# A change to a kernel

A Trainium2 kernel in raw Bass. Each change is traced through the code before it is run; then its result is given, and at the end why.

## The inputs

From the reference program:

~~~python
D_MODEL = 1024
BATCH = 1
SEQ = 512
DEPTH = 2
HEAD_DIM = 64
NSA_HEADS = 4
NSA_KV_HEADS = 1
CMP_LEN = 32
CMP_STRIDE = 16
CMP_HIDDEN = 128
SEL_BLOCK = 64
SEL_TOP = 16
NSA_WINDOW = 512
MLA_HEADS = 4
MLA_Q_RANK = 256
MLA_KV_RANK = 128
MLA_NOPE = 64
MLA_ROPE = 32
MLA_V = 64
ROPE_THETA = 10000.0
SWA_HEADS = 8
SWA_KV_HEADS = 1
SWA_WINDOW = 128
REL_BUCKETS = 32
REL_MAX_DIST = 512
N_BIAS_HEADS = NSA_HEADS + SWA_HEADS
Q_BLOCK = 128
NORM_EPS = 1e-6
NEG = -1e30
BIG = 1e9
W_A = NSA_HEADS * HEAD_DIM
W_B = MLA_HEADS * MLA_V
W_C = SWA_HEADS * HEAD_DIM
D_MIX = W_A + W_B + W_C
A_Q = NSA_HEADS * HEAD_DIM
A_KV = 6 * NSA_KV_HEADS * HEAD_DIM
A_GATE = 3 * NSA_HEADS
B_CQ = MLA_Q_RANK
B_CKV = MLA_KV_RANK
B_KR = MLA_ROPE
C_Q = SWA_HEADS * HEAD_DIM
C_KV = 2 * SWA_KV_HEADS * HEAD_DIM
IN_SIZES = (A_Q, A_KV, A_GATE, B_CQ, B_CKV, B_KR, C_Q, C_KV, D_MIX)
D_IN = A_Q + A_KV + A_GATE + B_CQ + B_CKV + B_KR + C_Q + C_KV + D_MIX
D_MIX_2 = D_MODEL
D_POOL = D_MIX_2 // 2
def setup_inputs(seed=0):
    out = dict(first_inputs(seed))
    for name, value in second_inputs(seed + 1).items():
        if name != "x":
            out[name + "_2"] = value
    return out
def setup_inputs(seed=0):
    import zlib
    import numpy as np
    out = dict(_drawn_inputs(seed))
    spreads = {}
    factors = {'swa_sinks': 4.89, 'pool_scale_2': 8.0, 'hgrn_norm_g_2': 8.0}
    for name, (base, spread) in spreads.items():
        noise = np.random.default_rng([zlib.crc32(name.encode()), seed]).standard_normal(out[name].shape)
        drawn = base * np.exp(spread * noise) if base else spread * noise
        out[name] = __import__('jax').numpy.asarray(drawn.astype(out[name].dtype))
    for name, factor in factors.items():
        out[name] = (out[name] * factor).astype(out[name].dtype)
    return out
~~~

## The kernel

This version passes the check below. Parts that the changes do not touch are left out, as marked.

~~~python
import math
from contextlib import ExitStack
import numpy as np
import concourse.bass as bass
from concourse import mybir
ALU = mybir.AluOpType
ACT = mybir.ActivationFunctionType
AX_X = mybir.AxisListType.X
F32 = mybir.dt.float32
F32R = mybir.dt.float32r
P = 128
T = 512
D = 1024
DC = D // P
NT = T // P
DEPTH = 2
HD = 64
A_HEADS, B_HEADS, C_HEADS = 4, 4, 8
CMP_LEN, CMP_STRIDE = 32, 16
NCMP = T // CMP_STRIDE - 1
ROPE = 32
# ... lines 22 to 27 left out
FF = ((8 * D // 3 + 127) // 128) * 128
FC = FF // P
KH = FC // 2
ALPHA = (2.0 * DEPTH) ** 0.25
HH = 4
POOL_WINDOWS = (2, 4, 8, 16)
PADT = max(POOL_WINDOWS)
(C_QA, C_KSLC, C_KWIN, C_V, C_CMP, C_CQ, C_CKV, C_KR, C_QC, C_KC, C_GATE, C_Z, N_IN) = (
    0, 2, 3, 4, 5, 6, 8, 9, 10, 14, 15, 16, 24)
D_U, D_Q, D_F, D_V, D_G, N_IN2 = 0, 4, 8, 12, 16, 20
S_GPRE, S_GPOST, S_QN, S_KVN, S_SINK, S_PE = 0, 8, 16, 18, 19, 27
S_UQ = S_PE + CMP_LEN
# ... lines 40 to 44 left out
Q_LNG, Q_LNB, Q_PS, Q_HG, Q_LB, Q_FIRST, Q_NOTFIRST, Q_PW = 0, 24, 48, 52, 53, 61, 62, 63
N_S2 = Q_PW + HH * P
# ... lines 47 to 52 left out
RAW_RING = 4
HL_RING = 2
# ... lines 55 to 64 stand in the diff
        self.base, at = {}, 0
        for name, n in phases:
# ... lines 67 to 76 stand in the diff
        sp.dma_start(self.raw[:, u, 0:w], src[bass.ds(layer * self.n[name] + i, 1)].rearrange("o p k -> (o p) k")
                     ).then_inc(self.w_loaded[u], 16)
    def start(self, sp):
        for u in range(RAW_RING):
            self.fetch(sp, self.names[0], 0, u, u)
def load_weights(sp, st, l, name):
    n, base = st.n[name], st.base[name]
    with sp.Fori(1, n // UNROLL) as j:
        for u in range(UNROLL):
            sp.wait_ge(st.w_split, l * st.per_layer + base + j * UNROLL + u + 1)
            st.fetch(sp, name, l, j * UNROLL + u, u)
    after = st.names.index(name) + 1
    nxt, layer = (st.names[after], l) if after < len(st.names) else (st.names[0], l * -1 + (DEPTH - 1))
# ... lines 90 to 133 stand in the diff
        count[0] += 1
        ins.then_inc(sem, 1)
        eng.wait_ge(sem, count[0])
    return link
class Kit:
    def __init__(self, nc, ctx, dram):
        self.nc, self.sem_ctx, self.d = nc, ctx, dram
        self.groups = {}
# ... lines 142 to 149 left out
    def sems(self, tag, names):
        if tag not in self.groups:
            g, nums = {}, []
            for n in names:
                g[n] = self.sem_ctx.enter_context(self.nc.semaphore(f"{tag}_{n}"))
                nums.append(g[n].num)
            runs = []
            for n in sorted(nums):
                if runs and runs[-1].stop == n:
                    runs[-1] = range(runs[-1].start, n + 1)
                else:
                    runs.append(range(n, n + 1))
            self.groups[tag] = (g, runs)
        return self.groups[tag][0]
# ... lines 164 to 173 stand in the diff
    with ExitStack() as ctx:
        def sb(name, shape):
            return ctx.enter_context(nc.sbuf_tensor(name, shape, F32))
# ... lines 177 to 184 left out
        block = ctx.enter_context(nc.Block())
        @block.sync
        def _(sp):
            for dst, src in ((rel, "rel"), (hot, "hot"), (msk, "msk"), (kit.k1, "k1")):
                sp.dma_start(dst[:], d[src]).then_inc(s["loaded"], 16)
            sp.dma_start(kit.x[:], d["x"]).then_inc(s["x_loaded"], 16)
            kit.stream.start(sp)
            sp.wait_ge(s["vec_made"], 2)
            sp.dma_start(d["scratch"], vec[:]).then_inc(s["stored"], 16)
            sp.wait_ge(s["stored"], 16)
            src = d["scratch"]
            sp.dma_start(ha[:], bass.AP(src.tensor, src.offset, [[1, P], [2 * T, A_HEADS], [1, 896]])
                         ).then_inc(s["read_a"], 16)
            sp.dma_start(hc[:], bass.AP(src.tensor, src.offset + A_HEADS * 2 * T + 256,
                                        [[1, P], [2 * T, C_HEADS], [1, 256]])).then_inc(s["read_c"], 16)
# ... lines 200 to 205 stand in the diff
                          ).then_inc(s["vec_mm"], 1)
            ex = kit.k1[:, K_EX:K_EX + P]
            pe.wait_ge(s["read_a"], 16)
            for h in range(A_HEADS):
                pe.matmul(bank[2 + h % 2][:], ex, ha[:, h, 0:T], start=True, stop=True).then_inc(s["turned"], 1)
                for n in range(NT):
                    at = 415 - P * n
                    mm = pe.matmul(bank[4 + h % 2][:, n * 32:n * 32 + NCMP], ex,
# ... lines 214 to 241 left out
                              .rearrange("p (a b) -> p a b", a=2)).then_inc(s["kept"], 1)
# ... lines 243 to 249 stand in the diff
        s = kit.sems("in1", DENSE + ("small", "sq_made", "sq_summed", "ln_made", "rstd_made", "hn_made", "xhi_made",
                                     "xlo_made"))
        block = ctx.enter_context(nc.Block())
        @block.sync
        def _(sp):
            load_weights(sp, st, l, "w_in")
        @block.scalar
        def _(a):
# ... lines 258 to 267 left out
            for c in range(DC):
                a.wait_ge(s["hn_made"], c + 1)
                a.activation(kit.xh[:, c, :], hn[:, c, :], ACT.Copy).then_inc(s["xhi_made"], 1)
# ... lines 271 to 277 stand in the diff
        @block.vector
        def _(v):
            v.wait_ge(s["small"], 32)
            v.wait_ge(s["rstd_made"], 1)
            for c in range(DC):
                v.scalar_tensor_tensor(hn[:, c, :], kit.x[:, c, :], kit.s1[:, S_GPRE + c:S_GPRE + c + 1], rs[:, 1, :],
                                       ALU.mult, ALU.mult).then_inc(s["hn_made"], 1)
                if c >= 1:
                    v.wait_ge(s["xhi_made"], c)
                    v.tensor_tensor(kit.xl[:, c - 1, :], hn[:, c - 1, :], kit.xh[:, c - 1, :].bitcast(F32), ALU.subtract
                                    ).then_inc(s["xlo_made"], 1)
# ... lines 289 to 304 stand in the diff
def phase_prepare(kit):
    nc, bank, proj, s1, k1 = kit.nc, kit.bank, kit.proj, kit.s1, kit.k1
    with ExitStack() as ctx:
        def sb(name, shape):
            return ctx.enter_context(nc.sbuf_tensor(name, shape, F32))
# ... lines 310 to 320 left out
        block = ctx.enter_context(nc.Block())
# ... lines 322 to 461 left out
        def _(g):
            kit.clear(g, "in1")
# ... lines 464 to 490 left out
def phase_attention(kit):
    nc, bank, proj = kit.nc, kit.bank, kit.proj
# ... lines 493 to 506 left out
    with ExitStack() as ctx:
        def sb(name, shape):
            return ctx.enter_context(nc.sbuf_tensor(name, shape, F32))
        lg = sb("lg", [P, L_RING, T])
        pt = sb("pt", [P, PT_RING, T])
# ... lines 512 to 518 left out
        SB, TB, OB, XB = bank[0:2], bank[2:4], bank[4:6], bank[6:8]
        ident = kit.k1[:, K_ID:K_ID + P]
        block = ctx.enter_context(nc.Block())
# ... lines 522 to 603 left out
                    v.tensor_tensor_reduce(lg[:, i % L_RING, 0:u["width"]], SB[i % 2][:, 0:u["width"]], bias(u), -1.0,
                                           start, ALU.add, ALU.min, negm[:, i:i + 1]).then_inc(s["logits"], 1)
# ... lines 606 to 653 left out
        def _(a):
            for i in range(NU + TURN_LAG):
                if i < NU:
# ... lines 657 to 661 left out
                    if u["kind"] == "swa":
                        a.activation(es[:, i:i + 1], kit.s1[:, S_SINK + u["h"]:S_SINK + u["h"] + 1], ACT.Exp,
                                     bias=negm[:, i:i + 1]).then_inc(s["sinks"], 1)
# ... lines 665 to 672 left out
        def _(g):
            kit.clear(g, "prep")
# ... lines 675 to 681 stand in the diff
        s = kit.sems("out1", OUT1_SEMS)
        block = ctx.enter_context(nc.Block())
        mixed = kit.proj[:, C_Z:C_Z + DC, :]
        @block.sync
        def _(sp):
            load_weights(sp, st, l, "w_out")
        @block.scalar
        def _(a):
            for c in range(DC):
                a.activation(kit.xh[:, c, :], mixed[:, c, :], ACT.Copy).then_inc(s["mhi_made"], 1)
# ... lines 692 to 698 stand in the diff
            for c in range(DC):
                if c >= 2:
                    a.wait_ge(s["sq_summed"], c - 1)
# ... lines 702 to 707 left out
        def _(v):
            for c in range(DC):
# ... lines 710 to 716 stand in the diff
                                       ALU.mult, ALU.mult).then_inc(s["scaled"], 1)
            for c in range(DC):
                v.wait_ge(s["scaled"], c + 1)
# ... lines 720 to 728 stand in the diff
                          ).then_inc(s["sq_summed"], 1)
        @block.gpsimd
        def _(g):
            kit.clear(g, "att")
def phase_leave(kit, tags):
    st = kit.stream
    with kit.nc.Block() as block:
        @block.sync
        def _(sp):
            wait_stream_end(sp, st)
    with kit.nc.Block() as block:
        @block.gpsimd
# ... lines 741 to 801 stand in the diff
                    g.tensor_tensor(hm[:, f, :], sg[:, f, :], ub[:, f, :], ALU.mult).then_inc(s["h_made"], 1)
                    g.wait_ge(s["hhi_made"], j * 2 + f + 1)
                    at = bass.ds(j * 2 + f, 1)
                    g.tensor_tensor(hl[:, at, :].rearrange("p o t -> p (o t)"), hm[:, f, :],
                                    hh[:, at, :].rearrange("p o t -> p (o t)").bitcast(F32), ALU.subtract
# ... lines 807 to 827 stand in the diff
        @block.gpsimd
        def _(g):
# ... lines 830 to 897 stand in the diff
            load_weights(sp, st, l, "w_in_2")
# ... lines 899 to 919 stand in the diff
    W = HH * T
    with ExitStack() as ctx:
        def sb(name, shape):
            return ctx.enter_context(nc.sbuf_tensor(name, shape, F32))
        bb = sb("bb", [P, W])
# ... lines 925 to 939 stand in the diff
                             "lev_mm", "acc_made", "at_made", "v_turned", "v_kept", "qe_exp", "qe_made", "kd_made",
# ... lines 941 to 946 left out
        LNLB, LNOM, DIF = 3, 4, 5
# ... lines 948 to 950 left out
        block = ctx.enter_context(nc.Block())
# ... lines 952 to 1094 left out
                v.tensor_tensor(xl_, el_, kl_, ALU.mult).then_inc(s["x_made"], 1)
                v.tensor_tensor(xr_, er_, qr_, ALU.mult).then_inc(s["x_made"], 1)
# ... lines 1097 to 1138 left out
        def _(pe):
# ... lines 1140 to 1187 left out
            for n in range(NT):
                if n >= 1:
                    pe.wait_ge(s["st_made"], 1 if n == 1 else 1 + HH * (n - 1))
                for h in range(HH):
                    out = bank[n][:, h * P:(h + 1) * P]
                    mm = pe.matmul(out, vrow[:, n, h, :], at[:, n, h, :], start=True, stop=n == 0)
                    if n:
                        mm = pe.matmul(out, sta[:, n - 1, h, :], q[:, cols(h, n)], start=False, stop=True)
# ... lines 1196 to 1201 left out
            for c in range(HH):
                if c >= 2:
                    pe.wait_ge(s["hi_made"], c - 1)
                pe.matmul(bank[4 + c % 2][:], kit.s2[:, Q_PW + c * P:Q_PW + (c + 1) * P], p2[:, D_U + c, :],
                          start=True, stop=True).then_inc(s["p_mm"], 1)
# ... lines 1207 to 1214 stand in the diff
                u = p2[:, D_U + i, :]
                link(g.tensor_tensor(pl[:, 0, PADT + 1:], u[:, 1:], u[:, :T - 1], ALU.add))
# ... lines 1217 to 1221 left out
                link(g.tensor_scalar(m[:, PADT:], m[:, PADT:], 1.0 / w, None, ALU.mult))
# ... lines 1223 to 1237 stand in the diff
    with ctx:
        kit = Kit(nc, ctx, dram)
        def sb(c, name, shape, dt=F32):
            return c.enter_context(nc.sbuf_tensor(name, shape, dt))
        kit.bank = [ctx.enter_context(nc.psum_tensor(f"bank{i}", [P, T], F32)) for i in range(8)]
        kit.x = sb(ctx, "x", [P, DC, T])
        kit.xh = sb(ctx, "xh", [P, DC, T], F32R)
        kit.xl = sb(ctx, "xl", [P, DC, T], F32R)
        kit.ones = sb(ctx, "ones", [P, P])
        kit.eps = sb(ctx, "eps", [P, 2])
        with ExitStack() as c1:
# ... lines 1249 to 1257 left out
            kit.sems("out1", OUT1_SEMS)
# ... lines 1259 to 1275 left out
                phase_out1(kit, l)
# ... lines 1277 to 1308 stand in the diff
    r = lambda a, n: np.arange(a, a + n)
    pad = lambda n: np.full(n, -1)
    kv = [r(o[1] + i * HD, HD) for i in range(6)]
    kr = r(o[5], ROPE)
# ... lines 1313 to 1362 left out
def tiles(w, kp=DC):
# ... lines 1364 to 1366 left out
def by_partition(v):
    return v.reshape(v.shape[0], -1, P).transpose(0, 2, 1)
def layouts(i):
    k1, k2, hot, msk, flags = shape_constants()
    L = DEPTH
    w_in = np.concatenate([i["w_in"], np.zeros((L, D, 1), np.float32)], axis=2)[:, :, in_columns()]
# ... lines 1373 to 1376 left out
    s1 = np.concatenate([
        by_partition(i["norm_pre"]), by_partition(i["norm_post"]), by_partition(i["mla_q_norm"]),
        by_partition(i["mla_kv_norm"]), np.broadcast_to(i["swa_sinks"][:, None, :], (L, P, C_HEADS)), pe, uq,
# ... lines 1380 to 1389 stand in the diff
        u = tiles(i[f"ffn{k}_up_2"]).reshape(L, FC, 1, P, DC * P)
        return np.concatenate([g, u], axis=2).reshape(-1, P, DC * P)
# ... lines 1392 to 1394 left out
        "w_in_2": tiles(i["w_in_2"]), "w_out_2": tiles(i["w_out_2"]), "up1": up(1), "up2": up(2),
        "down1": tiles(i["ffn1_down_2"], KH), "down2": tiles(i["ffn2_down_2"], KH),
    }
def program(nc, arrays, stop=None):
    dram = {}
    for name, a in arrays.items():
        dram[name] = nc.dram_tensor(f"in_{name}", a.shape, F32, kind="ExternalInput").ap()
    dram["scratch"] = nc.dram_tensor("bias_by_distance", (A_HEADS + C_HEADS, 2 * T), F32, kind="Internal").ap()
    dram["out"] = nc.dram_tensor("out", (P, DC, T), F32, kind="ExternalOutput").ap()
# ... lines 1404 to 1413 left out
~~~

## The check

Each version is built for the chip and then run in the instruction-level simulator with its race detector on. The run must end, and the outputs must be finite and agree with the reference within bounds. A version can fail by a data race, a semaphore race, a deadlock, NaN or inf, wrong values, a read of memory that it has not written, or a refusal by the build. The simulator fills memory that was never written with NaN and refuses most reads of bytes that still belong to an earlier tile. The race detector takes semaphore waits and drains, with what follows from them, as order. Queue order serves between TensorE's matmuls and transposes, except in the row-tile case below; on another engine it does not order a compute instruction's write after an earlier compute instruction's read, whatever the distance. It also counts as data races, when nothing orders them, two engines on one PSUM bank and 32-partition quadrant, reads included; two matmuls from different row tiles of one tiling mode into one bank and quadrant; and two Pool instructions in which different Q7 cores both read or both write the same 16 partitions, the cores being counted from each operand's start partition. A wait on an engine's compute instruction covers its earlier compute instructions. Most reads of SBUF or PSUM bytes last written under another tensor's name are refused, padding included.

## Change 1, to the kernel above

~~~diff
--- before.py
+++ after.py
@@ -55,10 +55,11 @@
 UNROLL = 4
 class Stream:
     def __init__(self, nc, ctx, tag, phases, dram, width):
-        self.nc = nc
+        self.nc, self.tag, self.width = nc, tag, width
         self.raw = ctx.enter_context(nc.sbuf_tensor(f"{tag}_raw", [P, RAW_RING, width], F32))
         self.w_loaded = [ctx.enter_context(nc.semaphore(f"{tag}_w_loaded{u}")) for u in range(RAW_RING)]
-        self.w_split = ctx.enter_context(nc.semaphore(f"{tag}_w_split"))
+        self.hi_made, self.w_split, self.mm_done = (ctx.enter_context(nc.semaphore(f"{tag}_{x}"))
+                                                    for x in ("hi_made", "w_split", "mm_done"))
         self.dram = dram
         self.n = dict(phases)
         self.names = [name for name, _ in phases]
@@ -67,10 +68,13 @@
             self.base[name] = at
             at += n
         self.per_layer = at
-    def loaded_after(self, l, j):
-        return (l * (self.per_layer // RAW_RING) + j + 1) * 16
+    def allocate_parts(self, ctx, tag=""):
+        self.hi = ctx.enter_context(self.nc.sbuf_tensor(f"{self.tag}{tag}_hi", [P, HL_RING, self.width], F32R))
+        self.lo = ctx.enter_context(self.nc.sbuf_tensor(f"{self.tag}{tag}_lo", [P, HL_RING, self.width], F32R))
     def split_after(self, l, i):
         return l * self.per_layer + i + 1 + RAW_RING
+    def done_after(self, l, i):
+        return l * self.per_layer + i + 1 + HL_RING
     def fetch(self, sp, name, layer, i, u):
         src = self.dram[name]
         w = src.shape[2]
@@ -90,44 +94,60 @@
     for u in range(UNROLL):
         sp.wait_ge(st.w_split, l * st.per_layer + base + n + u + 1)
         st.fetch(sp, nxt, layer, u, u)
-class Parts:
-    def __init__(self, nc, ctx, tag, kp):
-        self.kp = kp
-        self.hi = ctx.enter_context(nc.sbuf_tensor(f"{tag}_hi", [P, HL_RING, kp * P], F32R))
-        self.lo = ctx.enter_context(nc.sbuf_tensor(f"{tag}_lo", [P, HL_RING, kp * P], F32R))
-def split_weights(v, st, pt, sems, l, name, first=0, last=None):
-    hi_made, mm_done = sems["hi_made"], sems["mm_done"]
-    base, w = st.base[name], pt.kp * P
-    last = st.n[name] if last is None else last
-    with v.Fori(first // UNROLL, last // UNROLL) as j:
+def split_tile(v, st, l, i, j, u, w):
+    g, r = l * st.per_layer + i + j * UNROLL + u, (i + u) % RAW_RING
+    h = (i + u) % HL_RING
+    first = (i + u) // RAW_RING * RAW_RING
+    v.wait_ge(st.w_loaded[r], (l * (st.per_layer // RAW_RING) + first // RAW_RING + j + 1) * 16)
+    v.wait_ge(st.mm_done, g + 1)
+    v.tensor_copy(st.hi[:, h, 0:w], st.raw[:, r, 0:w]).then_inc(st.hi_made, 1)
+    v.wait_ge(st.hi_made, g + 1)
+    v.tensor_tensor(st.lo[:, h, 0:w], st.raw[:, r, 0:w], st.hi[:, h, 0:w].bitcast(F32), ALU.subtract
+                    ).then_inc(st.w_split, 1)
+def split_weights(v, st, l, name, first, kp, kp_next):
+    n, at = st.n[name], st.base[name] + first
+    with v.Fori(0, n // UNROLL - 1) as j:
         for u in range(UNROLL):
-            s = u % HL_RING
-            v.wait_ge(st.w_loaded[u], st.loaded_after(l, base // RAW_RING + j))
-            v.wait_ge(mm_done, j * UNROLL + u + 1)
-            v.tensor_copy(pt.hi[:, s, :], st.raw[:, u, 0:w]).then_inc(hi_made, 1)
-            v.wait_ge(hi_made, j * UNROLL + u + 1)
-            v.tensor_tensor(pt.lo[:, s, :], st.raw[:, u, 0:w], pt.hi[:, s, :].bitcast(F32), ALU.subtract
-                            ).then_inc(st.w_split, 1)
-def dense_products(pe, st, pt, sems, l, name, xh, xl, banks, pieces=1, first=0, last=None):
-    mm_done, out_taken = sems["mm_done"], sems["out_taken"]
-    per = UNROLL // pieces
+            split_tile(v, st, l, at, j, u, kp * P)
+    for u in range(UNROLL):
+        split_tile(v, st, l, at + n - UNROLL, 0, u, (kp if u < UNROLL - first else kp_next) * P)
+def three_products(pe, st, out, slot, k, xh, xl, kx, start, stop, low=None):
+    wh = st.hi[:, slot, k * P:(k + 1) * P]
+    wl = st.lo[:, slot, k * P:(k + 1) * P]
+    if low in (None, False):
+        pe.matmul(out[:], wh, xh[:, kx, :], start=start, stop=False)
+        pe.matmul(out[:], wl, xh[:, kx, :], start=False, stop=False)
+    if low in (None, True):
+        return pe.matmul(out[:], wh, xl[:, kx, :], start=False, stop=stop)
+def dense_tile(pe, st, out_taken, l, name, kp, xh, xl, banks, pieces, j, u):
     base = st.base[name]
-    last = st.n[name] if last is None else last
-    with pe.Fori(first // UNROLL, last // UNROLL) as j:
+    out, h = banks[(u // pieces) % len(banks)], u % pieces
+    pe.wait_ge(st.w_split, st.split_after(l, base + j * UNROLL + u))
+    if h == 0:
+        pe.wait_ge(out_taken, j * (UNROLL // pieces) + u // pieces + 1)
+    for k in range(kp):
+        kx = h * kp + k
+        mm = three_products(pe, st, out, u % HL_RING, k, xh, xl, kx, kx == 0, kx == pieces * kp - 1)
+    mm.then_inc(st.mm_done, 1)
+def dense_products(pe, st, out_taken, l, name, kp, xh, xl, banks, pieces=1, first=0):
+    with pe.Fori(first // UNROLL, st.n[name] // UNROLL) as j:
         for u in range(UNROLL):
-            out = banks[(u // pieces) % len(banks)]
-            h = u % pieces
-            pe.wait_ge(st.w_split, st.split_after(l, base + j * UNROLL + u))
-            if h == 0:
-                pe.wait_ge(out_taken, j * per + u // pieces + 1)
-            for k in range(pt.kp):
-                wh = pt.hi[:, u % HL_RING, k * P:(k + 1) * P]
-                wl = pt.lo[:, u % HL_RING, k * P:(k + 1) * P]
-                kx = h * pt.kp + k
-                pe.matmul(out[:], wh, xh[:, kx, :], start=kx == 0, stop=False)
-                pe.matmul(out[:], wh, xl[:, kx, :], start=False, stop=False)
-                mm = pe.matmul(out[:], wl, xh[:, kx, :], start=False, stop=kx == pieces * pt.kp - 1)
-            mm.then_inc(mm_done, 1)
+            dense_tile(pe, st, out_taken, l, name, kp, xh, xl, banks, pieces, j, u)
+def dense_on_arrival(pe, st, s, l, name, kp, xh, xl, banks):
+    base = st.base[name]
+    pe.wait_ge(st.w_split, st.split_after(l, base + 1))
+    pe.wait_ge(s["out_taken"], 2)
+    for k in range(kp):
+        pe.wait_ge(s["xhi_made"], k + 1)
+        for u in range(2):
+            three_products(pe, st, banks[u], u, k, xh, xl, k, k == 0, k == kp - 1, low=False)
+        pe.wait_ge(s["xlo_made"], k + 1)
+        for u in range(2):
+            mm = three_products(pe, st, banks[u], u, k, xh, xl, k, k == 0, k == kp - 1, low=True)
+            if k == kp - 1:
+                mm.then_inc(st.mm_done, 1)
+    for u in range(2, UNROLL):
+        dense_tile(pe, st, s["out_taken"], l, name, kp, xh, xl, banks, 1, 0, u)
 def linker(eng, sem):
     count = [0]
     def link(ins):
@@ -164,10 +184,10 @@
     def clear(self, pool, tag):
         for run in self.groups[tag][1]:
             pool.sem_clear(run)
-DENSE = ("hi_made", "mm_done", "out_taken")
+DENSE = ("out_taken",)
 OUT1_SEMS = DENSE + ("mhi_made", "mlo_made", "sq_made", "sq_summed", "ln_made", "rstd_made", "scaled", "x_made")
-LN_SEMS = DENSE + ("alpha", "r_made", "summed", "mean_made", "cent_made", "sq_made", "sq_summed", "ln_made",
-                   "rstd_made", "norm_made", "x_made", "xhi_made", "xlo_made")
+LN_SEMS = DENSE + ("alpha", "small", "c0_mm", "c0_made", "shifted", "sum_made", "sqsum_made", "sq_made", "sum_mm",
+                   "sqsum_mm", "mean_made", "meansq_made", "var_made", "ln_made", "rstd_made")
 def phase_start(kit):
     nc, d = kit.nc, kit.d
     bank = kit.bank
@@ -200,6 +220,7 @@
             sp.wait_ge(s["x_loaded"], 16)
         @block.tensor
         def _(pe):
+            pe.sem_inc(kit.stream.mm_done, HL_RING)
             pe.wait_ge(s["loaded"], 64)
             for i in range(2):
                 pe.matmul(bank[i][0:A_HEADS + C_HEADS, :], rel[:], hot[:, i * T:(i + 1) * T], start=True, stop=True
@@ -243,7 +264,8 @@
 def phase_project1(kit, l):
     nc, d, bank = kit.nc, kit.d, kit.bank
     with ExitStack() as ctx:
-        st, pt = kit.stream, Parts(nc, ctx, "in1", DC)
+        st = kit.stream
+        st.allocate_parts(ctx, "in")
         hn = kit.proj[:, C_Z:C_Z + DC, :]
         sq = ctx.enter_context(nc.sbuf_tensor("sq1", [P, 2, T], F32))
         rs = ctx.enter_context(nc.sbuf_tensor("rs1", [P, 2, T], F32))
@@ -271,7 +293,7 @@
             a.sem_inc(s["out_taken"], 2)
             with a.Fori(0, N_IN // UNROLL) as j:
                 for u in range(UNROLL):
-                    a.wait_ge(s["mm_done"], j * UNROLL + u + 1 + HL_RING)
+                    a.wait_ge(st.mm_done, st.done_after(l, st.base["w_in"] + j * UNROLL + u))
                     a.activation(kit.proj[:, bass.ds(j * UNROLL + u, 1), :].rearrange("p o t -> p (o t)"), bank[u % 2][:],
                                  ACT.Copy).then_inc(s["out_taken"], 1)
             a.wait_ge(s["small"], 32)
@@ -289,16 +311,15 @@
             v.wait_ge(s["xhi_made"], DC)
             v.tensor_tensor(kit.xl[:, DC - 1, :], hn[:, DC - 1, :], kit.xh[:, DC - 1, :].bitcast(F32), ALU.subtract
                             ).then_inc(s["xlo_made"], 1)
-            split_weights(v, st, pt, s, l, "w_in")
+            split_weights(v, st, l, "w_in", 0, DC, DC)
         @block.tensor
         def _(pe):
             for c in range(DC):
                 pe.wait_ge(s["sq_made"], c + 1)
                 pe.matmul(bank[2][:], kit.ones[:], sq[:, c % 2, :], start=c == 0, stop=c == DC - 1
                           ).then_inc(s["sq_summed"], 1)
-            pe.sem_inc(s["mm_done"], HL_RING)
             pe.wait_ge(s["xlo_made"], DC)
-            dense_products(pe, st, pt, s, l, "w_in", kit.xh, kit.xl, bank[0:2])
+            dense_products(pe, st, s["out_taken"], l, "w_in", DC, kit.xh, kit.xl, bank[0:2])
         @block.gpsimd
         def _(g):
             kit.clear(g, "out1")
@@ -675,7 +696,8 @@
 def phase_out1(kit, l):
     nc, d, bank = kit.nc, kit.d, kit.bank
     with ExitStack() as ctx:
-        st, pt = kit.stream, Parts(nc, ctx, "out1", DC)
+        st = kit.stream
+        st.allocate_parts(ctx, "out")
         y = ctx.enter_context(nc.sbuf_tensor("y1", [P, DC, T], F32))
         sq = ctx.enter_context(nc.sbuf_tensor("sq3", [P, 2, T], F32))
         rs = ctx.enter_context(nc.sbuf_tensor("rs3", [P, 2, T], F32))
@@ -692,7 +714,7 @@
             a.sem_inc(s["out_taken"], 2)
             with a.Fori(0, DC // UNROLL) as j:
                 for u in range(UNROLL):
-                    a.wait_ge(s["mm_done"], j * UNROLL + u + 1 + HL_RING)
+                    a.wait_ge(st.mm_done, st.done_after(l, st.base["w_out"] + j * UNROLL + u))
                     a.activation(y[:, bass.ds(j * UNROLL + u, 1), :].rearrange("p o t -> p (o t)"), bank[u % 2][:],
                                  ACT.Copy).then_inc(s["out_taken"], 1)
             a.wait_ge(s["out_taken"], 2 + DC)
@@ -710,7 +732,7 @@
                 v.wait_ge(s["mhi_made"], c + 1)
                 v.tensor_tensor(kit.xl[:, c, :], mixed[:, c, :], kit.xh[:, c, :].bitcast(F32), ALU.subtract
                                 ).then_inc(s["mlo_made"], 1)
-            split_weights(v, st, pt, s, l, "w_out")
+            split_weights(v, st, l, "w_out", 0, DC, DC)
             v.wait_ge(s["rstd_made"], 1)
             for c in range(DC):
                 v.scalar_tensor_tensor(y[:, c, :], y[:, c, :], kit.s1[:, S_GPOST + c:S_GPOST + c + 1], rs[:, 1, :],
@@ -720,9 +742,8 @@
                 v.tensor_tensor(kit.x[:, c, :], kit.x[:, c, :], y[:, c, :], ALU.add).then_inc(s["x_made"], 1)
         @block.tensor
         def _(pe):
-            pe.sem_inc(s["mm_done"], HL_RING)
             pe.wait_ge(s["mlo_made"], DC)
-            dense_products(pe, st, pt, s, l, "w_out", kit.xh, kit.xl, bank[0:2])
+            dense_products(pe, st, s["out_taken"], l, "w_out", DC, kit.xh, kit.xl, bank[0:2])
             for c in range(DC):
                 pe.wait_ge(s["sq_made"], c + 1)
                 pe.matmul(bank[2][:], kit.ones[:], sq[:, c % 2, :], start=c == 0, stop=c == DC - 1
@@ -741,61 +762,82 @@
         def _(g):
             for tag in tags:
                 kit.clear(g, tag)
-            for sem in st.w_loaded + [st.w_split]:
+            for sem in st.w_loaded + [st.hi_made, st.w_split, st.mm_done]:
                 g.sem_clear(sem)
 def wait_stream_end(sp, st):
     for u in range(RAW_RING):
         sp.wait_ge(st.w_loaded[u], (DEPTH * st.per_layer // RAW_RING + 1) * 16)
-def phase_split_x(kit):
-    nc, d = kit.nc, kit.d
-    s = kit.sems("split", ("hi_made", "lo_made", "loaded"))
+MEAN, RSTD = 0, 1
+def phase_enter2(kit):
+    nc, d, st = kit.nc, kit.d, kit.stream
+    s = kit.sems("enter2", ("loaded", "set"))
     with nc.Block() as block:
         @block.sync
         def _(sp):
+            st.start(sp)
+            sp.dma_start(kit.s2[:], d["s2"][0]).then_inc(s["loaded"], 16)
             sp.dma_start(kit.k2[:], d["k2"]).then_inc(s["loaded"], 16)
-            kit.stream.start(sp)
-            sp.wait_ge(s["loaded"], 16)
-        @block.scalar
-        def _(a):
-            for c in range(DC):
-                a.activation(kit.xh[:, c, :], kit.x[:, c, :], ACT.Copy).then_inc(s["hi_made"], 1)
+            sp.wait_ge(s["loaded"], 32)
+        @block.tensor
+        def _(pe):
+            pe.sem_inc(st.mm_done, HL_RING)
         @block.vector
         def _(v):
-            v.sem_inc(kit.stream.w_split, RAW_RING)
-            for c in range(DC):
-                v.wait_ge(s["hi_made"], c + 1)
-                v.tensor_tensor(kit.xl[:, c, :], kit.x[:, c, :], kit.xh[:, c, :].bitcast(F32), ALU.subtract
-                                ).then_inc(s["lo_made"], 1)
-def phase_ffn_up(kit, l, tag, hh, hl):
+            v.sem_inc(st.w_split, RAW_RING)
+            v.memset(kit.ln[:, MEAN, :], 0.0).then_inc(s["set"], 1)
+            v.memset(kit.ln[:, RSTD, :], 1.0).then_inc(s["set"], 1)
+            for u in range(HL_RING):
+                split_tile(v, st, 0, 0, 0, u, DC * P)
+APPLY_SEMS = ("cent_made", "norm_made", "x_made", "xhi_made", "xlo_made")
+def apply_vector(v, kit, s, which):
+    x, g = kit.x, Q_LNG + which * DC
+    for c in range(DC):
+        v.tensor_tensor(x[:, c, :], x[:, c, :], kit.ln[:, MEAN, :], ALU.subtract).then_inc(s["cent_made"], 1)
+        v.wait_ge(s["cent_made"], c + 1)
+        v.scalar_tensor_tensor(x[:, c, :], x[:, c, :], kit.s2[:, g + c:g + c + 1], kit.ln[:, RSTD, :], ALU.mult, ALU.mult
+                               ).then_inc(s["norm_made"], 1)
+def apply_scalar(a, kit, s, which):
+    x, b = kit.x, Q_LNB + which * DC
+    for c in range(DC):
+        a.wait_ge(s["norm_made"], c + 1)
+        off = kit.s2[:, b + c:b + c + 1]
+        a.activation(kit.xh[:, c, :], x[:, c, :], ACT.Identity, bias=off).then_inc(s["xhi_made"], 1)
+        a.activation(x[:, c, :], x[:, c, :], ACT.Identity, bias=off).then_inc(s["x_made"], 1)
+def apply_gpsimd(g, kit, s):
+    for c in range(DC):
+        g.wait_ge(s["x_made"], c + 1)
+        g.tensor_tensor(kit.xl[:, c, :], kit.x[:, c, :], kit.xh[:, c, :].bitcast(F32), ALU.subtract
+                        ).then_inc(s["xlo_made"], 1)
+def phase_ffn_up(kit, l, tag, hh, hl, which):
     nc, d, bank = kit.nc, kit.d, kit.bank
-    n = 2 * FC
+    n, base = 2 * FC, kit.stream.base[tag]
     with ExitStack() as ctx:
-        st, pt = kit.stream, Parts(nc, ctx, tag, DC)
+        st = kit.stream
         sg = ctx.enter_context(nc.sbuf_tensor(f"{tag}_sg", [P, 2, T], F32))
         ub = ctx.enter_context(nc.sbuf_tensor(f"{tag}_ub", [P, 2, T], F32))
         hm = ctx.enter_context(nc.sbuf_tensor(f"{tag}_hm", [P, 2, T], F32))
-        s = kit.sems("up", DENSE + ("small", "h_made", "hhi_made", "hlo_made"))
+        s = kit.sems("up", DENSE + APPLY_SEMS + ("h_made", "hhi_made", "hlo_made"))
         block = ctx.enter_context(nc.Block())
         @block.sync
         def _(sp):
             load_weights(sp, st, l, tag)
         @block.scalar
         def _(a):
-            a.dma_start(kit.s2[:], d["s2"][bass.ds(l, 1)].rearrange("o p k -> (o p) k")).then_inc(s["small"], 16)
             a.sem_inc(s["out_taken"], 2)
+            apply_scalar(a, kit, s, which)
             with a.Fori(0, n // UNROLL) as j:
                 for f in range(2):
-                    a.wait_ge(s["mm_done"], j * UNROLL + 2 * f + 1 + HL_RING)
+                    a.wait_ge(st.mm_done, st.done_after(l, base + j * UNROLL + 2 * f))
                     a.activation(sg[:, f, :], bank[0][:], ACT.Silu).then_inc(s["out_taken"], 1)
-                    a.wait_ge(s["mm_done"], j * UNROLL + 2 * f + 2 + HL_RING)
+                    a.wait_ge(st.mm_done, st.done_after(l, base + j * UNROLL + 2 * f + 1))
                     a.activation(ub[:, f, :], bank[1][:], ACT.Copy).then_inc(s["out_taken"], 1)
                     a.wait_ge(s["h_made"], j * 2 + f + 1)
                     a.activation(hh[:, bass.ds(j * 2 + f, 1), :].rearrange("p o t -> p (o t)"), hm[:, f, :], ACT.Copy
                                  ).then_inc(s["hhi_made"], 1)
-            a.wait_ge(s["small"], 16)
         @block.gpsimd
         def _(g):
             kit.clear(g, "ln")
+            apply_gpsimd(g, kit, s)
             with g.Fori(0, n // UNROLL) as j:
                 for f in range(2):
                     g.wait_ge(s["out_taken"], j * UNROLL + 2 * f + 4)
@@ -807,21 +849,25 @@
                                     ).then_inc(s["hlo_made"], 1)
         @block.vector
         def _(v):
-            split_weights(v, st, pt, s, l, tag)
+            apply_vector(v, kit, s, which)
+            split_weights(v, st, l, tag, HL_RING, DC, KH)
         @block.tensor
         def _(pe):
-            pe.sem_inc(s["mm_done"], HL_RING)
-            dense_products(pe, st, pt, s, l, tag, kit.xh, kit.xl, bank[0:2])
-def phase_dense_ln(kit, l, tag, cleared, xh, xl, kp, pieces, scale, which):
+            dense_on_arrival(pe, st, s, l, tag, DC, kit.xh, kit.xl, bank[0:2])
+            dense_products(pe, st, s["out_taken"], l, tag, DC, kit.xh, kit.xl, bank[0:2], first=UNROLL)
+def phase_dense_ln(kit, l, tag, cleared, xh, xl, kp, kp_next, pieces, scale, next_small=False):
     nc, d, bank, x = kit.nc, kit.d, kit.bank, kit.x
-    n = DC * pieces
-    per = UNROLL // pieces
+    n, base = DC * pieces, kit.stream.base[tag]
+    last = DC - 1
     with ExitStack() as ctx:
-        st, pt = kit.stream, Parts(nc, ctx, tag, kp)
-        yt = ctx.enter_context(nc.sbuf_tensor(f"{tag}_yt", [P, 2, T], F32))
-        rs = ctx.enter_context(nc.sbuf_tensor(f"{tag}_rs", [P, 2, T], F32))
+        st = kit.stream
+        sq = ctx.enter_context(nc.sbuf_tensor(f"{tag}_sq", [P, 2, T], F32))
+        acc = ctx.enter_context(nc.sbuf_tensor(f"{tag}_acc", [P, 2, T], F32))
+        c0 = ctx.enter_context(nc.sbuf_tensor(f"{tag}_c0", [P, T], F32))
         s = kit.sems("ln", LN_SEMS)
         block = ctx.enter_context(nc.Block())
+        def shifted(c):
+            return (2, 1)[c] if c < 2 else c + 1
         @block.sync
         def _(sp):
             load_weights(sp, st, l, tag)
@@ -830,68 +876,90 @@
             kit.clear(g, cleared)
             for c in range(DC):
                 g.tensor_scalar(x[:, c, :], x[:, c, :], ALPHA, None, ALU.mult).then_inc(s["alpha"], 1)
-            g.sem_inc(s["r_made"], 2)
+            def shift(c):
+                g.tensor_tensor(x[:, c, :], x[:, c, :], c0[:], ALU.subtract).then_inc(s["shifted"], 1)
             g.wait_ge(s["alpha"], DC)
-            with g.Fori(0, DC // per) as j:
-                for u in range(per):
-                    g.wait_ge(s["out_taken"], j * per + u + 3)
-                    xc = x[:, bass.ds(j * per + u, 1), :].rearrange("p o t -> p (o t)")
-                    g.tensor_tensor(xc, xc, yt[:, u % 2, :], ALU.add).then_inc(s["r_made"], 1)
+            g.wait_ge(s["c0_made"], 1)
+            shift(1)
+            shift(0)
+            for c in range(1, last):
+                shift(c + 1)
+                g.wait_ge(s["out_taken"], c + 3)
+                g.wait_ge(s["shifted"], shifted(c))
+                if c > 1:
+                    g.wait_ge(s["sum_made"], c - 1)
+                g.tensor_tensor(acc[:, 0, :], x[:, 0, :] if c == 1 else acc[:, 0, :], x[:, c, :], ALU.add
+                                ).then_inc(s["sum_made"], 1)
+                g.wait_ge(s["sq_made"], c + 1)
+                if c > 1:
+                    g.wait_ge(s["sqsum_made"], c - 1)
+                g.tensor_tensor(acc[:, 1, :], sq[:, 0, :] if c == 1 else acc[:, 1, :], sq[:, c % 2, :], ALU.add
+                                ).then_inc(s["sqsum_made"], 1)
         @block.scalar
         def _(a):
-            a.sem_inc(s["out_taken"], 2)
-            with a.Fori(0, DC // per) as j:
-                for u in range(per):
-                    a.wait_ge(s["mm_done"], j * UNROLL + (u + 1) * pieces + HL_RING)
-                    a.wait_ge(s["r_made"], j * per + u + 1)
-                    a.activation(yt[:, u % 2, :], bank[u % 2][:], ACT.Copy, scale=scale).then_inc(s["out_taken"], 1)
-            a.wait_ge(s["summed"], 1)
-            a.activation(rs[:, 0, :], bank[2][:], ACT.Copy, scale=1.0 / D).then_inc(s["mean_made"], 1)
+            if next_small:
+                a.dma_start(kit.s2[:], d["s2"][bass.ds(l + 1, 1)].rearrange("o p k -> (o p) k")).then_inc(s["small"], 16)
+            a.wait_ge(s["c0_mm"], 1)
+            a.activation(c0[:], bank[2][:], ACT.Copy, scale=1.0 / P).then_inc(s["c0_made"], 1)
             for c in range(DC):
-                a.wait_ge(s["cent_made"], c + 1)
+                if c == 0:
+                    a.wait_ge(s["shifted"], shifted(0))
+                else:
+                    a.wait_ge(s["out_taken"], c + 3)
                 if c >= 2:
-                    a.wait_ge(s["sq_summed"], c - 1)
-                a.activation(yt[:, c % 2, :], x[:, c, :], ACT.Square).then_inc(s["sq_made"], 1)
-            a.wait_ge(s["sq_summed"], DC)
-            a.activation(rs[:, 0, :], bank[3][:], ACT.Ln, bias=kit.eps[:, 1:2], scale=1.0 / D).then_inc(s["ln_made"], 1)
+                    a.wait_ge(s["sqsum_made"], max(1, c - 2))
+                a.activation(sq[:, c % 2, :], x[:, c, :], ACT.Square).then_inc(s["sq_made"], 1)
+            a.wait_ge(s["sum_mm"], 1)
+            a.activation(c0[:], bank[2][:], ACT.Square, scale=1.0 / D).then_inc(s["meansq_made"], 1)
+            a.activation(kit.ln[:, MEAN, :], bank[2][:], ACT.Copy, scale=1.0 / D).then_inc(s["mean_made"], 1)
+            a.wait_ge(s["var_made"], 1)
+            a.activation(c0[:], c0[:], ACT.Ln, bias=kit.eps[:, 1:2]).then_inc(s["ln_made"], 1)
             a.wait_ge(s["ln_made"], 1)
-            a.activation(rs[:, 1, :], rs[:, 0, :], ACT.Exp, scale=-0.5).then_inc(s["rstd_made"], 1)
-            for c in range(DC):
-                b = kit.s2[:, Q_LNB + which * DC + c:Q_LNB + which * DC + c + 1]
-                a.wait_ge(s["norm_made"], c + 1)
-                a.activation(kit.xh[:, c, :], x[:, c, :], ACT.Identity, bias=b).then_inc(s["xhi_made"], 1)
-                a.activation(x[:, c, :], x[:, c, :], ACT.Identity, bias=b).then_inc(s["x_made"], 1)
+            a.activation(kit.ln[:, RSTD, :], c0[:], ACT.Exp, scale=-0.5).then_inc(s["rstd_made"], 1)
+            if next_small:
+                a.wait_ge(s["small"], 16)
         @block.vector
         def _(v):
-            split_weights(v, st, pt, s, l, tag)
-            v.wait_ge(s["mean_made"], 1)
-            for c in range(DC):
-                v.tensor_tensor(x[:, c, :], x[:, c, :], rs[:, 0, :], ALU.subtract).then_inc(s["cent_made"], 1)
-            v.wait_ge(s["rstd_made"], 1)
-            for c in range(DC):
-                v.scalar_tensor_tensor(x[:, c, :], x[:, c, :], kit.s2[:, Q_LNG + which * DC + c:Q_LNG + which * DC + c + 1],
-                                       rs[:, 1, :], ALU.mult, ALU.mult).then_inc(s["norm_made"], 1)
-            for c in range(DC):
-                v.wait_ge(s["x_made"], c + 1)
-                v.tensor_tensor(kit.xl[:, c, :], x[:, c, :], kit.xh[:, c, :].bitcast(F32), ALU.subtract
-                                ).then_inc(s["xlo_made"], 1)
+            def split(i):
+                split_tile(v, st, l, base, 0, i, (kp if i < n else kp_next) * P)
+            for i in range(n):
+                if i < n - 1:
+                    split(i + HL_RING)
+                if i % pieces == pieces - 1:
+                    c = i // pieces
+                    v.wait_ge(st.mm_done, st.done_after(l, base + i))
+                    if c == 0:
+                        v.wait_ge(s["alpha"], 1)
+                    else:
+                        v.wait_ge(s["shifted"], shifted(c))
+                    v.scalar_tensor_tensor(x[:, c, :], bank[c % 2][:], scale, x[:, c, :], ALU.mult, ALU.add
+                                           ).then_inc(s["out_taken"], 1)
+            split(n + HL_RING - 1)
+            v.wait_ge(s["sqsum_mm"], 1)
+            v.wait_ge(s["meansq_made"], 1)
+            v.scalar_tensor_tensor(c0[:], bank[3][:], 1.0 / D, c0[:], ALU.mult, ALU.subtract).then_inc(s["var_made"], 1)
         @block.tensor
         def _(pe):
-            pe.sem_inc(s["mm_done"], HL_RING)
-            dense_products(pe, st, pt, s, l, tag, xh, xl, bank[0:2], pieces)
-            for c in range(DC):
-                pe.wait_ge(s["r_made"], c + 3)
-                mm = pe.matmul(bank[2][:], kit.ones[:], x[:, c, :], start=c == 0, stop=c == DC - 1)
-            mm.then_inc(s["summed"], 1)
-            for c in range(DC):
-                pe.wait_ge(s["sq_made"], c + 1)
-                pe.matmul(bank[3][:], kit.ones[:], yt[:, c % 2, :], start=c == 0, stop=c == DC - 1
-                          ).then_inc(s["sq_summed"], 1)
+            pe.sem_inc(s["out_taken"], 2)
+            for u in range(UNROLL):
+                dense_tile(pe, st, s["out_taken"], l, tag, kp, xh, xl, bank[0:2], pieces, 0, u)
+                if u == pieces:
+                    pe.wait_ge(s["out_taken"], 3)
+                    pe.matmul(bank[2][:], kit.ones[:], x[:, 0, :], start=True, stop=True).then_inc(s["c0_mm"], 1)
+            dense_products(pe, st, s["out_taken"], l, tag, kp, xh, xl, bank[0:2], pieces, first=UNROLL)
+            pe.wait_ge(s["sum_made"], last - 1)
+            pe.matmul(bank[2][:], kit.ones[:], acc[:, 0, :], start=True, stop=False)
+            pe.wait_ge(s["sqsum_made"], last - 1)
+            pe.matmul(bank[3][:], kit.ones[:], acc[:, 1, :], start=True, stop=False)
+            pe.wait_ge(s["out_taken"], DC + 2)
+            pe.matmul(bank[2][:], kit.ones[:], x[:, last, :], start=False, stop=True).then_inc(s["sum_mm"], 1)
+            pe.wait_ge(s["sq_made"], DC)
+            pe.matmul(bank[3][:], kit.ones[:], sq[:, last % 2, :], start=False, stop=True).then_inc(s["sqsum_mm"], 1)
 def phase_project2(kit, l, p2):
     nc, d, bank = kit.nc, kit.d, kit.bank
     with ExitStack() as ctx:
-        st, pt = kit.stream, Parts(nc, ctx, "in2", DC)
-        s = kit.sems("in2", DENSE)
+        st = kit.stream
+        s = kit.sems("in2", DENSE + APPLY_SEMS)
         block = ctx.enter_context(nc.Block())
         @block.sync
         def _(sp):
@@ -899,21 +967,24 @@
         @block.scalar
         def _(a):
             a.sem_inc(s["out_taken"], 2)
+            apply_scalar(a, kit, s, 1)
             with a.Fori(0, N_IN2 // UNROLL) as j:
                 for u in range(UNROLL):
-                    a.wait_ge(s["mm_done"], j * UNROLL + u + 1 + HL_RING)
+                    a.wait_ge(st.mm_done, st.done_after(l, st.base["w_in_2"] + j * UNROLL + u))
                     a.activation(p2[:, bass.ds(j * UNROLL + u, 1), :].rearrange("p o t -> p (o t)"), bank[u % 2][:],
                                  ACT.Copy).then_inc(s["out_taken"], 1)
         @block.vector
         def _(v):
-            split_weights(v, st, pt, s, l, "w_in_2")
+            apply_vector(v, kit, s, 1)
+            split_weights(v, st, l, "w_in_2", HL_RING, DC, DC)
         @block.tensor
         def _(pe):
-            pe.sem_inc(s["mm_done"], HL_RING)
-            dense_products(pe, st, pt, s, l, "w_in_2", kit.xh, kit.xl, bank[0:2])
+            dense_on_arrival(pe, st, s, l, "w_in_2", DC, kit.xh, kit.xl, bank[0:2])
+            dense_products(pe, st, s["out_taken"], l, "w_in_2", DC, kit.xh, kit.xl, bank[0:2], first=UNROLL)
         @block.gpsimd
         def _(g):
             kit.clear(g, "ln")
+            apply_gpsimd(g, kit, s)
 LEVELS = (64, 32, 16, 8, 4, 2, 1)
 def phase_mixers(kit, p2):
     nc, bank = kit.nc, kit.bank
@@ -925,15 +996,14 @@
         kk = sb("kk", [P, W])
         df = sb("df", [P, 2, W])
         xx = sb("xx", [P, 2, W])
-        kr = sb("kr", [P, NT, HH, P])
+        kr = p2[:, D_F:D_F + HH, :].rearrange("p n (h c) -> p n h c", h=HH)
         vrow = sb("vrow", [P, NT, HH, P])
-        at = sb("at", [P, NT, HH, P])
-        ad = sb("ad", [P, NT * HH, 32])
-        tm = sb("tm", [P, NT * HH, 32])
+        at = p2[:, D_V:D_V + HH, :].rearrange("p n (h t) -> p n h t", h=HH)
+        pl = p2[:, D_V:D_V + HH, :].rearrange("p n t -> p (n t)")[:, 0:2 * (PADT + T)].rearrange("p (s t) -> p s t", s=2)
+        ad, tm = (kit.ln[:, i, :].rearrange("p (a t) -> p a t", t=32) for i in range(2))
         sta = sb("sta", [P, 3, HH, P])
         el = sb("el", [P, NT * HH])
         lbv = sb("lbv", [P, 6, HH])
-        pl = sb("pl", [P, 2, PADT + T])
         ident = kit.k2[:, 0:P]
         s = kit.sems("mix", ("chain_v", "abs_f", "exp_f", "ln_f", "ls_made", "km_made", "k_made", "a_made", "m_made", "lb_in",
                              "lb_act", "lb_made", "e2", "e3", "e4", "b_made", "sub_made", "exp_made", "x_made", "top_mm",
@@ -1207,8 +1277,7 @@
         @block.gpsimd
         def _(g):
             kit.clear(g, "in2")
-            g.memset(at[:, 0:2, :, :], 0.0).then_inc(s["zeroed"], 1)
-            g.memset(at[:, 2:4, :, :], 0.0).then_inc(s["zeroed"], 1)
+            g.wait_ge(s["v_turned"], NT)
             link = linker(g, s["pool_chain"])
             link(g.memset(pl[:, :, 0:PADT], 0.0))
             for i, w in enumerate(POOL_WINDOWS):
@@ -1223,15 +1292,34 @@
                 link(g.tensor_tensor(m[:, :PADT], m[:, :PADT], kit.k2[:, M_INV + i * PADT:M_INV + (i + 1) * PADT], ALU.mult))
                 g.tensor_tensor(u, m, u, ALU.subtract).then_inc(s["pooled"], 1)
                 g.wait_ge(s["pooled"], i + 1)
-def phase_store(kit, stream=None):
+            g.memset(at[:, 0:2, :, :], 0.0).then_inc(s["zeroed"], 1)
+            g.memset(at[:, 2:4, :, :], 0.0).then_inc(s["zeroed"], 1)
+def phase_store(kit):
     nc, d = kit.nc, kit.d
-    s = kit.sems("store", ("stored",))
+    s = kit.sems("store", APPLY_SEMS + ("stored",))
     with nc.Block() as block:
+        @block.vector
+        def _(v):
+            apply_vector(v, kit, s, 0)
+        @block.scalar
+        def _(a):
+            for c in range(DC):
+                a.wait_ge(s["norm_made"], c + 1)
+                a.activation(kit.x[:, c, :], kit.x[:, c, :], ACT.Identity, bias=kit.s2[:, Q_LNB + c:Q_LNB + c + 1]
+                             ).then_inc(s["x_made"], 1)
         @block.sync
         def _(sp):
-            sp.dma_start(d["out"], kit.x[:]).then_inc(s["stored"], 16)
-            if stream:
-                wait_stream_end(sp, stream)
+            for c in range(0, DC, 2):
+                sp.wait_ge(s["x_made"], c + 2)
+                sp.dma_start(d["out"][:, c:c + 2, :], kit.x[:, c:c + 2, :]).then_inc(s["stored"], 16)
+            wait_stream_end(sp, kit.stream)
+            sp.wait_ge(s["stored"], 16 * DC // 2)
+def phase_store_plain(kit):
+    s = kit.sems("store", ("stored",))
+    with kit.nc.Block() as block:
+        @block.sync
+        def _(sp):
+            sp.dma_start(kit.d["out"], kit.x[:]).then_inc(s["stored"], 16)
             sp.wait_ge(s["stored"], 16)
 def hybrid_kernel(nc, dram, stop=None):
     ctx = ExitStack()
@@ -1277,32 +1365,34 @@
             phase_leave(kit, ("start", "out1"))
         kit.sem_ctx = ctx
         if stop == "block1":
-            phase_store(kit)
+            phase_store_plain(kit)
             return
         with ExitStack() as c1:
             kit.stream = Stream(nc, c1, "two", (("up1", 2 * FC), ("down1", 2 * DC), ("w_in_2", N_IN2), ("w_out_2", DC),
                                                 ("up2", 2 * FC), ("down2", 2 * DC)), dram, KH * P)
             kit.k2 = sb(c1, "k2", [P, N_K2])
             kit.s2 = sb(c1, "s2", [P, N_S2])
-            phase_split_x(kit)
+            kit.ln = sb(c1, "ln", [P, 2, T])
+            kit.stream.allocate_parts(c1)
+            phase_enter2(kit)
             kit.sems("ln", LN_SEMS)
             with nc.Fori(0, DEPTH) as l:
                 with ExitStack() as c2:
                     hh = sb(c2, "hh1", [P, FC, T], F32R)
                     hl = sb(c2, "hl1", [P, FC, T], F32R)
-                    phase_ffn_up(kit, l, "up1", hh, hl)
-                    phase_dense_ln(kit, l, "down1", "up", hh, hl, KH, 2, 0.5, 0)
+                    phase_ffn_up(kit, l, "up1", hh, hl, 0)
+                    phase_dense_ln(kit, l, "down1", "up", hh, hl, KH, DC, 2, 0.5)
                 with ExitStack() as c2:
                     p2 = sb(c2, "p2", [P, N_IN2, T])
                     phase_project2(kit, l, p2)
                     phase_mixers(kit, p2)
-                phase_dense_ln(kit, l, "w_out_2", "mix", kit.xh, kit.xl, DC, 1, 1.0, 1)
+                phase_dense_ln(kit, l, "w_out_2", "mix", kit.xh, kit.xl, DC, DC, 1, 1.0)
                 with ExitStack() as c2:
                     hh = sb(c2, "hh2", [P, FC, T], F32R)
                     hl = sb(c2, "hl2", [P, FC, T], F32R)
-                    phase_ffn_up(kit, l, "up2", hh, hl)
-                    phase_dense_ln(kit, l, "down2", "up", hh, hl, KH, 2, 0.5, 2)
-        phase_store(kit, kit.stream)
+                    phase_ffn_up(kit, l, "up2", hh, hl, 2)
+                    phase_dense_ln(kit, l, "down2", "up", hh, hl, KH, DC, 2, 0.5, next_small=True)
+        phase_store(kit)
 def in_columns():
     sizes = (A_HEADS * HD, 6 * HD, 3 * A_HEADS, 256, 128, ROPE, C_HEADS * HD, 2 * HD, D)
     o = np.concatenate([[0], np.cumsum(sizes)])
@@ -1380,10 +1470,18 @@
         ukv[:, :, :, 0].reshape(L, P, -1), ukv[:, :, :, 1].reshape(L, P, -1), w2[:, 0], w2[:, 0], w2[:, 1], w2[:, 1]], axis=2)
     w1 = i["cmp_w1"].reshape(L, 2, CMP_LEN, HD, P).transpose(0, 1, 3, 2, 4).reshape(L, P, CMP_LEN * P)
     lb = by_partition(i["lb_param_2"]).transpose(1, 0, 2).reshape(1, P, -1)
+    def ln_sets(v, neutral):
+        first = np.full((1, D), neutral, np.float32)
+        return np.concatenate([by_partition(np.concatenate([first, v[:-1, 2]])), by_partition(v[:, 0]),
+                               by_partition(v[:, 1])], axis=2)
     s2 = np.concatenate([
-        by_partition(i["ln_g_2"].reshape(L, -1)), by_partition(i["ln_b_2"].reshape(L, -1)),
+        ln_sets(i["ln_g_2"], 1), ln_sets(i["ln_b_2"], 0),
         by_partition(i["pool_scale_2"]), by_partition(i["hgrn_norm_g_2"]), np.broadcast_to(lb, (L, P, 2 * HH)), flags,
         i["pool_w_2"].transpose(0, 2, 1, 3).reshape(L, P, -1)], axis=2)
+    end = np.zeros((1, P, N_S2), np.float32)
+    end[0, :, Q_LNG:Q_LNG + DC] = by_partition(i["ln_g_2"][-1:, 2])[0]
+    end[0, :, Q_LNB:Q_LNB + DC] = by_partition(i["ln_b_2"][-1:, 2])[0]
+    s2 = np.concatenate([s2, end])
     assert s1.shape[2] == N_S1 and s2.shape[2] == N_S2
     def up(k):
         g = tiles(i[f"ffn{k}_gate_2"]).reshape(L, FC, 1, P, DC * P)
~~~

### Trace

1. Hunks in order.
- Stream gains `hi_made`, `mm_done`, `hi`/`lo`, and `done_after`.
- `split_tile`/`split_weights` use global counts, with 2-slot parts and a 4-slot raw ring. `dense_tile`, `dense_on_arrival` and `three_products` use banks 0-1.
- The semaphore lists change. `phase_start` adds 2 to `mm_done`; project1 and out1 switch to global counts; `phase_leave` clears `w_loaded` and three more stream semaphores.
- `phase_enter2` replaces the x split. The apply helpers move normalization to the next phase, through `kit.ln`.
- ffn_up and project2 use arrival order. dense_ln is rewritten with `sq`, `acc`, `c0`, banks 0-3 and `s2[l+1]`.
- Mixers alias `kr`, `at`, `pl` into `p2`, and `ad`, `tm` into `kit.ln`; zeroing moves last.
- Store applies the final norm; the s2 layout gains a third entry.

2. Stream arithmetic. FF=2816, FC=22, KH=11. Stream two has bases 0, 44, 60, 80, 88, 132 and per_layer 148, all multiples of 4. `split_tile` for tile g waits `mm_done >= g+1`. With 2 preloaded, that means tiles 0..g-2 are done, so slot g%2 is free. Its `w_loaded` wait for tile 4 (at=2, u=2, j=0) is (0+1+0+1)*16=32, the slot's second load. The last possible one, g=297, waits (37+37+0+1)*16=1200, which the final fetch supplies.

3. Does look-ahead split the wrong width or tile? For up1, `at`=2, the loop runs j=0..9 over tiles 2..41, then 42,43 use kp=8 and 44,45 use kp_next=11. For down1, `split(i + HL_RING)` covers 2..16 and the tail covers 17; tiles 16,17 use DC. Sync fetches tile 16 after `w_split >= base+n+1`, which is tile 12 split. No cycle: those splits come earlier on Vector. Project2 (n=20) and w_out_2 (n=8) both hand on DC, matching their successors.

4. Stream one has first=0, so `u < UNROLL - first` always selects kp. Tile 24 waits `mm_done>=25`, already met by w_in. Leaving clears all three shared semaphores before stream two starts; `phase_enter2` seeds `mm_done` with 2 and `w_split` with 4, so its two early splits can run.

5. `dense_on_arrival`: tiles 0,1 are split by the preceding phase. Bank u gets start on k=0's first product and stop on k=7's `wl`-free low product. Each of the two tiles increments `mm_done` once. Interleaved groups sit in different banks, so one start does not clear the other's bits, as the Trainium skill's PSUM page requires. Tile 2 waits `out_taken>=3`; ACT supplies it after its apply loop. Vector's tile 2 split waits for tile 0, which needs only norm, x and xlo chains. No cycle.

6. Apply helpers. Vector waits `cent_made` before overwriting x. ACT writes xh from x, then x in place from x. Is the second write ordered after the first read? There is no wait between them. The removed dense_ln had exactly this pair, `activation(kit.xh[:, c, :], x[:, c, :]...)` then `activation(x[:, c, :], x[:, c, :]...)`, in code that passes under the same detector; the pair is not a new access relation. Pool waits `x_made`, which also covers the earlier xh instruction.

7. dense_ln, start, pieces=2. Vector i=0 splits 2 (tile 0 done); i=1 splits 3, waits tile 1, takes chunk 0 after `alpha>=1`. PE runs tiles 0,1,2, then waits `out_taken>=3` (2 seeded by PE plus chunk 0) and forms c0. Vector i=2 splits 4 with tile 2 done; i=3 splits 5, needing tile 3, which PE issues after c0. Chunk 1 waits `shifted>=1`, Pool's `shift(1)`. With pieces=1, c0 comes after tile 1; Vector's chunk 0 needs tile 0 only. Both advance.

8. Can `out_taken` be met by different increments? PE waits `>=1` on its own increment of 2 before its first matmul; Vector's increments depend on `mm_done` afterwards. Later thresholds 3 and up are only Vector's.

9. Shift counts: order 1,0,2..7 gives `shifted` 1 for chunk 1, 2 for chunk 0, c+1 otherwise, as the helper returns. Pool c=1 waits out_taken 4, shifted 2, sq_made 2. c=6 waits out_taken 9, sum_made 5, sq_made 7. ACT chunk 2 and 3 wait `sqsum_made>=1`, which consumed both slots; chunk 7 waits 5, whose c=5 add read slot 1. PE reads acc after 6 sums; chunk 7 is added directly. Every chunk enters once.

10. c0 reuse: ACT's Square into c0 waits `sum_mm`, behind `out_taken>=10`, behind shifted 8, so all Pool reads of c0 are over. Vector waits both `sqsum_mm` and `meansq_made`; ACT waits `var_made`, then `ln_made`. Bank 2's second start follows ACT's c0 read through c0_made, Pool, sum_made. Vector reads bank 3 while ACT reads bank 2: separate banks. Variance is E[x²]-mean² on shifted data, so cancellation is mild.

11. Parameters: set l holds previous ln 2, then ln 0, ln 1; `which` 0,1,2 for up1, project2, up2 matches. `next_small` loads l+1 (up to 2; three entries exist) while no one reads s2, and waits. The first apply uses mean 0, rstd 1, gain 1, bias 0. Store uses set 2. Its DMAs wait x_made c+2 and total 64 on `stored`.

12. Clears: ln is cleared in up and project2, in2 in mixers, mix and up in dense_ln; each next use is at least a block later.

13. Mixers. Pool waits `v_turned` NT before touching D_V; pl takes 1056 of 2048 values. Each `pooled` is waited before the at memsets, so Pool's own reads precede zeroing. Who waits on `zeroed` and where PE turns v, and when D_F is last read against the kr write, are in omitted lines. A cycle or overlap there cannot be shown from the printed code. ad/tm use kit.ln after project2's reads, and dense_ln rewrites it before the next apply.

14. Space in mixers: x,xh,xl 49152; ones/eps 520; raw 22528; s2 2300; ln 4096; hi/lo 22528; p2 40960; bb,kk,df,xx,vrow,sta 63488; el,lbv 160. That is 205732 bytes plus k2, against about 212,800; k2 may take about 7,100 bytes. ffn_up is 49152+520+22528+2300+4096+22528+90112+12288=203524 plus k2. N_K2 is omitted, so this stays a residual risk. Mixers grow by only 1920 bytes over the passing version.

15. Weighing: the printed counts, banks, slots and parameters agree. The riskiest new access is at/pl over D_V, closed on the Pool side by `g.wait_ge(s["v_turned"], NT)`, with its PE/Vector side unseen; space follows. The forecast is a pass.

Verdict before the run: it passes the check (chance of passing: 80 in 100).

### Result

The version failed with a data race.

~~~text
RaceCondition: Single-core race (core 0)
READ(x) without proper synchronization with prior op WRITE(x) which is Pool instruction #68, but this READ is only synchronized with Pool instructions through #67.
Prior Instruction I-5221 :  PL TensorTensor out=[dt.float32@x_set:[[4096, 128], [1, 512]]] in=[dt.float32@x_set:[[4096, 128], [1, 512]], dt.float32@down1_c0_set:[[512, 128], [1, 512]]] op=AluOpType.subtract  update:S[ln_shifted]++1
Current Instruction I-5225 :  PL TensorTensor wait:S[ln_shifted]>=1 out=[dt.float32@down1_acc_set:[[1024, 128], [1, 512]]] in=[dt.float32@x_set:[[4096, 128], [1, 512]], dt.float32@x_set+512:[[4096, 128], [1, 512]]] op=AluOpType.add  update:S[ln_sum_made]++1
~~~

## Trying a fix

The current instruction is Pool's first sum, which reads `x[:, 0, :]` and `x[:, 1, :]` into `acc` and waits for `ln_shifted` >= 1. The prior one is a Pool subtraction of `c0` whose write reaches only Pool instruction #68; the wait covers Pool through #67. `shift(1)` raises `shifted` to 1 and `shift(0)` to 2, so `shifted(1)` returns 1 and leaves the write of chunk 0 unordered. Step 9 counts 2 here, but the code asks for 1. The added line `g.wait_ge(s["shifted"], shifted(c))` considers chunk c alone, while `x[:, 0, :] if c == 1` also reads chunk 0. A repair by this wait has to supply count 2 for c=1. Changing `shifted` itself would delay Vector's chunk 1, which needs only 1. From c=2 on, the sum reads `acc`, guarded by `sum_made`, and chunk c, guarded by count c+1.

~~~diff
--- before.py
+++ after.py
@@ -886,5 +886,5 @@
                 shift(c + 1)
                 g.wait_ge(s["out_taken"], c + 3)
-                g.wait_ge(s["shifted"], shifted(c))
+                g.wait_ge(s["shifted"], max(shifted(0), shifted(c)))
                 if c > 1:
                     g.wait_ge(s["sum_made"], c - 1)
~~~

For c=1 the wait becomes 2, which covers `shift(0)` and `shift(1)`; for c=2 to 6 it stays 3 to 7. Pool has issued `shift(1)`, `shift(0)` and `shift(2)` before it, so count 2 always arrives and no cycle or memory is added. The square sums wait for both slots, and the chunk 7 products for their own counts. The remaining risk is a second fault later on, chiefly where the mixers' aliases `at`, `pl` and `kr` meet left-out lines, or the space total. A pass is likely. Chance of passing: 82 in 100.

The patched version passed the check.

The pass confirms that count 2 before the first sum orders its read of chunk 0, and that no fault stood behind it in the check; the patched version was not run on a chip. The patch cures the fault and adds no order beyond it: only the c == 1 threshold changes. It gives up no part of the change and no overlap that was sound, and no other printed wait needs mending.

## Why change 1 failed

The deciding rule is the check's own: on Pool, queue order does not order this read after the earlier write, so a wait or an explicit drain must cover that write. Before the change, `g.wait_ge(s["alpha"], DC)` covered all of Pool's scalings, and each later sum read only its own chunk of x.

The chip is unclear. Both operands start at the same partition, so each core reads its own writes; the Trainium skill's GPSIMD page warns of partitions written by a different core.

The trace in hindsight. Step 9 went wrong. It first gives "`shifted` 1 for chunk 1, 2 for chunk 0", then writes "Pool c=1 waits out_taken 4, shifted 2, sq_made 2", taking the threshold to cover both operands without evaluating `shifted(1)`. The other two waits do not help: Vector takes chunk 1 after `shifted` >= 1, and Pool waits on `sq_made` only after the sum.

Step 6 closed its question about Scalar's read of x followed by an in-place write of x by pointing to the removed code. That is precedent, not a line that orders them. The patched version keeps the pair and passed, which shows only that this check did not object. Step 9's other counts for the sums, 9, 5 and 7 at c=6, recount correctly, and so does the byte sum of step 14.

To carry over. Where chunks are processed out of order and a helper maps a chunk to its semaphore count, check that the waits in front of an instruction together cover every operand it reads, the first trip's special operand above all, on Pool too when the producer is Pool itself.
